# A change to a kernel

A Trainium2 kernel in raw Bass. Each change is traced through the code before it is run; then its result is given, and at the end why.

## The inputs

From the reference program:

~~~python
D_MODEL = 1024
BATCH = 1
SEQ = 256
DEPTH = 1
CHUNK = 64
Q_BLOCK = 128
EPS = 1e-6
D_ATTN = D_MODEL // 2
HEAD_DIM = 64
N_HEADS = D_ATTN // HEAD_DIM
N_IDX_HEADS = 4
IDX_DIM = 64
TOPK_MAX = 256
D_POOL = D_MODEL // 2
POOL_WINDOWS = (2, 4, 8, 16)
N_POOL_GROUPS = len(POOL_WINDOWS)
POOL_GROUP_DIM = D_POOL // N_POOL_GROUPS
N_BRANCH = 2
N_EXPERTS = 32
TOP_K_EXPERTS = 4
D_EXPERT = D_MODEL
SWIGLU_LIMIT = 7.0
SWIGLU_ALPHA = 1.702
_WIDTHS = (D_ATTN, D_ATTN, D_ATTN, N_IDX_HEADS * IDX_DIM, IDX_DIM, N_IDX_HEADS, D_POOL, N_BRANCH * D_MODEL)
D_IN_PROJ = sum(_WIDTHS)
SPLIT_OFFSETS = tuple(int(v) for v in np.cumsum(_WIDTHS)[:-1])
kernel_name = "hybrid_dsa_pool_moe_block"
_drawn_inputs = setup_inputs
def setup_inputs(seed: int = 0) -> dict:
    key = jax.random.key(seed)
    ks = jax.random.split(key, 20)
    f32 = jnp.float32
    nrm = lambda k, shape, s: jax.random.normal(k, shape, f32) * s
    return {
        "x": nrm(ks[0], (BATCH, SEQ, D_MODEL), 1.0),
        "attn_norm_g": 1.0 + nrm(ks[1], (DEPTH, D_MODEL), 0.05),
        "w_in": nrm(ks[2], (DEPTH, D_MODEL, D_IN_PROJ), D_MODEL ** -0.5),
        "q_norm_g": 1.0 + nrm(ks[3], (DEPTH, HEAD_DIM), 0.05),
        "k_norm_g": 1.0 + nrm(ks[4], (DEPTH, HEAD_DIM), 0.05),
        "pool_w": nrm(ks[5], (DEPTH, N_POOL_GROUPS, POOL_GROUP_DIM, POOL_GROUP_DIM), POOL_GROUP_DIM ** -0.5),
        "pool_b": nrm(ks[6], (DEPTH, D_POOL), 0.02),
        "pool_scale": 1.0 + nrm(ks[7], (DEPTH, D_POOL), 0.05),
        "w_branch_attn": nrm(ks[8], (DEPTH, D_ATTN, D_MODEL), D_ATTN ** -0.5),
        "w_branch_pool": nrm(ks[9], (DEPTH, D_POOL, D_MODEL), D_POOL ** -0.5),
        "w_out": nrm(ks[10], (DEPTH, D_MODEL, D_MODEL), D_MODEL ** -0.5),
        "ffn_norm_g": 1.0 + nrm(ks[11], (DEPTH, D_MODEL), 0.05),
        "router_w": nrm(ks[12], (DEPTH, D_MODEL, N_EXPERTS), D_MODEL ** -0.5),
        "router_b": nrm(ks[13], (DEPTH, N_EXPERTS), 0.01),
        "expert_w1": nrm(ks[14], (DEPTH, N_EXPERTS, D_MODEL, 2 * D_EXPERT), D_MODEL ** -0.5),
        "expert_b1": nrm(ks[15], (DEPTH, N_EXPERTS, 2 * D_EXPERT), 0.02),
        "expert_w2": nrm(ks[16], (DEPTH, N_EXPERTS, D_EXPERT, D_MODEL), D_EXPERT ** -0.5),
        "expert_b2": nrm(ks[17], (DEPTH, N_EXPERTS, D_MODEL), 0.02),
    }
def setup_inputs(seed=0):
    import zlib
    import numpy as np
    out = dict(_drawn_inputs(seed))
    spreads = {}
    factors = {'q_norm_g': 4.13, 'k_norm_g': 3.072, 'expert_b1': 5.503, 'expert_b2': 6.362}
    for name, (base, spread) in spreads.items():
        noise = np.random.default_rng([zlib.crc32(name.encode()), seed]).standard_normal(out[name].shape)
        drawn = base * np.exp(spread * noise) if base else spread * noise
        out[name] = __import__('jax').numpy.asarray(drawn.astype(out[name].dtype))
    for name, factor in factors.items():
        out[name] = (out[name] * factor).astype(out[name].dtype)
    return out
~~~

## The kernel

This version passes the check below. Parts that the changes do not touch are left out, as marked.

~~~python
from contextlib import ExitStack
import concourse.bass as bass
from concourse import mybir
F32 = mybir.dt.float32
I32 = mybir.dt.int32
ALU = mybir.AluOpType
ACT = mybir.ActivationFunctionType
AX_X = mybir.AxisListType.X
P = 128
BANK = 512
EPS = 1e-6
CHUNK = 64
TOPK_MAX = 256
POOL_WINDOWS = (2, 4, 8, 16)
# ... lines 15 to 19 left out
TAKEN = -3.0e38
SLOTS = 64
FIRST_SLOTS = 64
def block_kernel(nc, x, attn_norm_g, w_in, q_norm_g, k_norm_g, pool_w, pool_b, pool_scale,
                 w_branch_attn, w_branch_pool, w_out, ffn_norm_g, router_w, router_b,
                 expert_w1, expert_b1, expert_w2, expert_b2, out):
    _, T, D = x.shape
    HD = q_norm_g.shape[1]
    DA = w_branch_attn.shape[1]
    H = DA // HD
    G = len(POOL_WINDOWS)
    E = router_w.shape[2]
    FE = expert_w2.shape[2]
    IH, ID = 4, 64
    TT = T // P
    KD = D // P
    KA = DA // P
# ... lines 37 to 40 left out
    COL_IQ = 3 * DA
    COL_IK = COL_IQ + IH * ID
    COL_IW = COL_IK + ID
    COL_U = COL_IW + IH
    COL_G = COL_U + DA
    W_IDX = COL_U - COL_IQ
    assert T == 2 * P and D == 1024 and DA == BANK and HD == 64 and FE == D and E == 32
    assert P % CHUNK == 0 and 2 * CHUNK == P and TOPK == CHUNK
    (B_IDX, B_K, B_Q, B_V, B_U, B_G0) = range(6)
    B_WA, B_WP, B_WO = B_G0 + 4, B_G0 + 5, B_G0 + 6
    N_BLOCKS = B_WO + 2
    POSITIONS = 6
    RING = 10
    CHUNK_N = 4096
# ... lines 55 to 58 left out
    with ExitStack() as ctx:
# ... lines 60 to 69 left out
        hT = scratch(0, 0, KD * T).rearrange("p (k t) -> p k t", k=KD)
# ... lines 71 to 81 left out
        ikT = scratch(6, 1536, T)
        relu = scratch(6, 1792, IH * KEYS_ALL).rearrange("p (h n) -> p h n", h=IH)
        score = scratch(7, 1280, KEYS_ALL)
        iwT = score[0:IH, 0:T]
        xs = sb("xs", [P, TT, D])
        xn = sb("xn", [P, TT, D])
        work = sb("work", [P, 8, BANK])
        squares, diffT, pooledT, v = (work[:, 0], work[:, 1:3], work[:, 3:5], work[:, 5:7])
        diffT = diffT.rearrange("p a (b t) -> p (a b) t", b=2)
        pooledT = pooledT.rearrange("p a (b t) -> p (a b) t", b=2)
        uT = xn[:, 0, :].rearrange("p (g t) -> p g t", g=G)
        sumT = xn[:, 1, :].rearrange("p (g t) -> p g t", g=G)
        mergedT = [xn[:, tt, :].rearrange("p (k t) -> p k t", k=KD) for tt in range(TT)]
        x1T = work[:, 1:5].rearrange("p a (b t) -> p a b t", b=4)
        hTe, act_e, gate_e, sig_e, lin_e, actT_e = (work[:, i] for i in range(6))
        out_e, rows_e = work[:, 6], work[:, 7]
        g2_rows = work[0:KD // W1_ROWS, 7, 0:W1_ROWS * P]
        pick = sb("pick", [P, TT, SLOTS])
        put = sb("put", [P, TT, 2 * SLOTS])
        putT = sb("putT", [P, TT * P])
        bias_pick = sb("bias_pick", [P, SLOTS])
        mod_e = sb("mod_e", [P, E])
        b1_rows = sb("b1_rows", [P, BANK])
        ident = sb("ident", [P, P])
        ones = sb("ones", [P, P])
        before = sb("before", [P, P])
        slot_id = sb("slot_id", [P, 2 * SLOTS])
        b2_rows = sb("b2_rows", [P, BANK])
# ... lines 110 to 115 stand in the diff
        V_G1, V_PB, V_PS, V_QK, V_G2 = 0, 8, 12, 16, 18
        pool_wsb = sb("pool_wsb", [P, G, P])
        inv_count = sb("inv_count", [P, G, 16])
        top8 = sb("top8", [P, TT, 8])
        stats = sb("stats", [P, 2, 4 * TT])
        head_ss = sb("head_ss", [P, 2 * TT, H])
        eps = sb("eps", [P, 1])
        neg_max = sb("neg_max", [P, TT, H])
        iw = sb("iw", [P, TT, IH])
# ... lines 125 to 132 left out
        weight = sb("weight", [P, TT, 4 * E])
# ... lines 134 to 137 left out
        bank = [ctx.enter_context(nc.psum_tensor(f"bank{i}", [P, BANK], F32)) for i in range(8)]
        acc = bank[0:4]
        ps_gate, ps_lin, ps_out, ps_gather = bank[4:8]
        x_in = [sem(f"x_in{i}") for i in range(TT)]
        small_in = sem("small_in")
        block_in = [sem(f"block_in{i}") for i in range(N_BLOCKS)]
        b2_in = sem("b2_in")
        chunk_in = [sem(f"chunk_in{i}") for i in range(RING)]
        TAIL = ((0, 2), (2, 3), (3, 4))
# ... lines 147 to 154 stand in the diff
            place_ok most_ok result_dve result_act stored bias_ok""".split()
        s = {n: sem(n) for n in names}
        dve_step, act_step, pool_step = sem("dve_step"), sem("act_step"), sem("pool_step")
        pick_ok, gathered, hTe_ok, gemm1, gate_ok, sig_ok, half_ok, glu_ok = (
            sem(n) for n in "pick_ok gathered hTe_ok gemm1 gate_ok sig_ok half_ok glu_ok".split())
        put_ok, put_ps, put_sb, actT_ps, actT_sb, gemm2, out_ok, lin_ok, rows_ok, rowsT_ps = (
            sem(n) for n in "put_ok put_ps put_sb actT_ps actT_sb gemm2 out_ok lin_ok rows_ok rowsT_ps".split())
        acc_done = sem("acc_done")
        f_w, f_pick, f_ps, f_hT, f_g1, f_gate, f_sig, f_lin, f_half, f_glu, f_actT, f_actTs, f_g2, f_out, f_ids, f_rows, f_rowsT = (
            sem("f_" + n) for n in "w pick ps hT g1 gate sig lin half glu actT actTs g2 out ids rows rowsT".split())
        block = ctx.enter_context(nc.Block())
        class Chain:
            def __init__(self, eng, step):
                self.eng, self.step, self.n = eng, step, 0
            def link(self, ins):
                self.n += 1
                ins.then_inc(self.step, 1)
                self.eng.wait_ge(self.step, self.n)
        def at_block(i):
            return ring[:, i % POSITIONS, :]
        def block_w(i, width, rows=KD):
# ... lines 176 to 181 stand in the diff
            return bank[(2 if h % 2 == 0 else 0) + h // 4][:, (h // 2 % 2) * T:(h // 2 % 2 + 1) * T]
        def prob(tt, h):
            return probs[:, h, KEY_AT[tt]:KEY_AT[tt] + KEYS[tt]]
        PROB_JOBS = [[(0, 4 * j + i, 0) for i in range(4)] for j in range(2)] + [
            [(1, 2 * j + i // 2, i % 2) for i in range(4)] for j in range(4)]
        PROB_AT = {u: BANK * j + P * i for j, job in enumerate(PROB_JOBS) for i, u in enumerate(job)}
        GATE_BANK = [2, 3, 4, 5]
# ... lines 189 to 234 left out
        def transpose_put(pe, dst=ps_out):
# ... lines 236 to 238 left out
        def up_bias(pe, first=True):
            for q in range(4):
                dst = (ps_gate, ps_lin)[q // 2][SLOTS * (q % 2):SLOTS * (q % 2 + 1), :]
# ... lines 242 to 244 left out
        def up(pe, w, c, rows=range(W1_ROWS), bias_first=True):
            for a in rows:
                k = c * W1_ROWS + a
                at = (k % 4) * P + (k // 4) * SLOTS
                for q in range(4):
                    dst = (ps_gate, ps_lin)[q // 2][SLOTS * (q % 2):SLOTS * (q % 2 + 1), :]
# ... lines 251 to 285 left out
        def build_bias_pick(e):
            return nc.vector.tensor_copy(bias_pick[:, :], mod_e[:, bass.ds(e, 1)].to_broadcast([P, SLOTS]))
        def rowsT_out():
            gain = vecs[:, V_G2:V_G2 + KD].rearrange("p (h j a) -> p j h a", h=2, a=1).to_broadcast([P, 4, 2, SLOTS])
            return nc.vector.tensor_tensor(hTe.rearrange("p (j h n) -> p j h n", j=4, h=2),
                                           ps_gather[:, :].rearrange("p (j h n) -> p j h n", j=4, h=2), gain, ALU.mult)
        def halves(parity):
            return slice(SLOTS * parity, SLOTS * (parity + 1))
        @block.sync
        def _(sp):
            for tt in range(TT):
                sp.dma_start(xs[:, tt, :], x[0, tt * P:(tt + 1) * P, :]).then_inc(x_in[tt], 16)
            def used(i):
                done, n = {B_IDX: (s["idx_ps"], 2), B_K: (s["k_ps"], TT), B_Q: (s["q_ps"], TT), B_V: (s["v_ps"], TT),
                           B_U: (s["uT_ps"], 2), B_WA: (s["branch_ps"], 2 * TT), B_WP: (s["branch_ps"], 2 * TT),
                           B_WO: (s["out_ps"], 2 * TT + 1)}.get(i, (s["gate_ps"], TT * (i - B_G0 + 1)))
                sp.wait_ge(done, n)
            def load_block(i):
                if i == B_IDX:
                    dst, src = block_w(i, W_IDX), w_in[0][:, COL_IQ:COL_U]
                elif i < B_WA:
                    col = {B_K: DA, B_Q: 0, B_V: 2 * DA, B_U: COL_U}.get(i, COL_G + (i - B_G0) * BANK)
                    dst, src = block_w(i, BANK), w_in[0][:, col:col + BANK]
                elif i == B_WA:
                    dst, src = block_w(i, D, KA), w_branch_attn[0]
                elif i == B_WP:
                    dst, src = block_w(i, D, KA), w_branch_pool[0]
                else:
                    half = i - B_WO
# ... lines 315 to 321 stand in the diff
            def load_w2(e, c):
                n = w2_chunk(e, c)
                sp.dma_start(chunk_slot(n), w2_dram(e, c)).then_inc(chunk_in[n % RING], 16)
            for i in range(N_BLOCKS):
                load_block(i)
            used(B_G0 + 2)
            load_w1(0, 0)
            sp.wait_ge(s["attn_ps"], TT)
# ... lines 330 to 336 left out
            sp.wait_ge(s["mergedT_ps"], 2 * TT)
# ... lines 338 to 342 left out
            def load_chunk(n, src):
                sp.dma_start(chunk_slot(n), src).then_inc(chunk_in[n % RING], 16)
            def load_step(i, j):
                e = i * TURN + j
                sp.wait_ge(chunk_used, e * 4 - 2)
                load_chunk(w1_chunk(j + 1, 0), w1_dram(e + 1, 0))
                sp.wait_ge(gemm1, e)
                load_chunk(w1_chunk(j + 1, 1), w1_dram(e + 1, 1))
                sp.wait_ge(chunk_used, e * 4 - 1)
                load_chunk(w1_chunk(j + 1, 2), w1_dram(e + 1, 2))
                sp.wait_ge(gemm2, e - 1)
                load_chunk(w1_chunk(j + 1, 3), w1_dram(e + 1, 3))
                for c in range(W2_CHUNKS):
                    sp.wait_ge(chunk_used, e * 4 + c)
                    load_chunk(w2_chunk(j, c), w2_dram(e, c))
            for c in range(W1_CHUNKS - 1):
                sp.wait_ge(chunk_used, c + 1)
                load_w1(2, c)
            sp.wait_ge(gemm1, 1)
            load_w1(2, W1_CHUNKS - 1)
            for c in range(W2_CHUNKS):
                sp.wait_ge(chunk_used, 4 + c)
# ... lines 365 to 371 left out
            sp.wait_ge(chunk_used, 4 * e - 2)
            load_w2(e, 0)
            sp.wait_ge(gemm1, e)
            load_w2(e, 1)
            sp.wait_ge(chunk_used, 4 * e - 1)
            load_w1(e + 1, 0)
            sp.wait_ge(gemm2, e - 1)
            load_w1(e + 1, 1)
            sp.wait_ge(chunk_used, 4 * e)
            load_w1(e + 1, 2)
            sp.wait_ge(chunk_used, 4 * e + 1)
            n, src, half = w1_chunk(e + 1, 3), w1_dram(e + 1, 3), CHUNK_N // 2
            sp.dma_start(chunk_slot(n)[:, 0:half], src[:, 0:half]).then_inc(chunk_in[n % RING], 16)
            sp.dma_start(chunk_slot(n)[:, half:CHUNK_N], src[:, half:CHUNK_N]).then_inc(late_in, 16)
            sp.wait_ge(chunk_used, 4 * e + 2)
            load_w2(e + 1, 0)
            sp.wait_ge(gemm1, e + 1)
            n, src = w2_chunk(e + 1, 1), w2_dram(e + 1, 1)
            for i, (a, b) in enumerate(TAIL):
                sp.dma_start(chunk_slot(n)[:, a * D:b * D], src[:, a * D:b * D]).then_inc(tail_in[i], 16)
            sp.wait_ge(s["most_ok"], 1)
            most_reg = sp.value_load(most_i[0:1, 0:1], min_val=0, max_val=T)
            with sp.If(most_reg > FIRST_SLOTS):
                with sp.Fori(0, PASSES) as r:
                    with sp.Fori(0, E) as e:
                        sp.wait_ge(acc_done, (r * E + e) * (2 * TT) + 2 * TT)
                        for c in range(W1_CHUNKS):
                            sp.dma_start(ring[:, c, :], w1_dram(e, c)).then_inc(f_w, 16)
                        for c in range(W2_CHUNKS):
                            sp.dma_start(ring[:, W1_CHUNKS + c, :], w2_dram(e, c)).then_inc(f_w, 16)
            for j in range(2 * TT):
                tt, cols = j // 2, slice((j % 2) * BANK, (j % 2 + 1) * BANK)
                sp.wait_ge((s["result_dve"], s["result_act"])[j % 2], tt + 1)
                sp.dma_start(out[0, tt * P:(tt + 1) * P, cols], xs[:, tt, cols]).then_inc(s["stored"], 16)
            sp.wait_ge(s["stored"], 16 * 2 * TT)
        @block.gpsimd
        def _(pool):
            chain = Chain(pool, pool_step)
            chain.link(nc.gpsimd.memset(ident[:, :], 0.0))
            nc.gpsimd.affine_select(out=ident[:, :], in_=ident[:, :], compare_op=ALU.not_equal, fill=1.0,
                                    base=0, pattern=[[-1, P]], channel_multiplier=1).then_inc(s["ident_ok"], 1)
            chain.link(nc.gpsimd.memset(ones[:, :], 1.0))
            nc.gpsimd.affine_select(out=before[:, :], in_=ones[:, :], compare_op=ALU.is_gt, fill=0.0,
                                    base=0, pattern=[[1, P]], channel_multiplier=-1).then_inc(s["consts"], 1)
            nc.gpsimd.iota(slot_id[:, :], [[0, 2], [1, SLOTS]], base=1, channel_multiplier=0,
                           allow_small_or_imprecise_dtypes=True).then_inc(s["consts"], 1)
            chain.link(nc.gpsimd.iota(inv_count[:, :, :], [[0, G], [1, 16]], base=1, channel_multiplier=0,
                                      allow_small_or_imprecise_dtypes=True))
            for g, w in enumerate(POOL_WINDOWS):
# ... lines 421 to 426 stand in the diff
                sh, w = 1 << j, POOL_WINDOWS[j]
                nc.gpsimd.tensor_copy(dst[:, j:G, 0:sh], src[:, j:G, 0:sh]).then_inc(pool_step, 1)
                chain.n += 1
                chain.link(nc.gpsimd.tensor_tensor(dst[:, j:G, sh:T], src[:, j:G, sh:T], src[:, j:G, 0:T - sh], ALU.add))
                nc.gpsimd.tensor_tensor(diffT[:, j, 0:w], dst[:, j, 0:w], inv_count[:, j, 0:w], ALU.mult).then_inc(pool_step, 1)
                chain.n += 1
                chain.link(nc.gpsimd.tensor_scalar_mul(diffT[:, j, w:T], dst[:, j, w:T], 1.0 / w))
                nc.gpsimd.tensor_tensor(diffT[:, j, :], diffT[:, j, :], uT[:, j, :], ALU.subtract).then_inc(s["diff_ok"], 1)
                src = dst
        @block.scalar
        def _(act):
            chain = Chain(act, act_step)
            act.dma_start(gain_rows[:, :], attn_norm_g[0].rearrange("(k p) -> k p", p=P)).then_inc(s["gain_in"], 16)
            act.wait_ge(s["vec_ok"], 1)
# ... lines 441 to 457 stand in the diff
                act.dma_start(vec_rows[row:row + n, :], src[0].rearrange("(k p) -> k p", p=P)).then_inc(s["vec_row_ok"], 16)
            for row, src in ((V_QK - V_PB, q_norm_g), (V_QK + 1 - V_PB, k_norm_g)):
                act.dma_start(vec_rows[row:row + 1, :].rearrange("a (h d) -> a h d", h=2),
                              src.rearrange("a (h d) -> a h d", h=1).to_broadcast([1, 2, HD])).then_inc(s["vec_row_ok"], 16)
            act.dma_start(rw[:, :, :].rearrange("p (c k) n -> p c (k n)", k=W1_ROWS), router_w[0].rearrange("(c p k) n -> p c (k n)", p=P, k=W1_ROWS)).then_inc(small_in, 16)
            act.dma_start(rb[:, :], router_b.to_broadcast([P, E])).then_inc(small_in, 16)
            for q in range(4):
                act.dma_start(b1_rows[E * q:E * (q + 1), :], expert_b1[0][:, q * BANK:(q + 1) * BANK]).then_inc(small_in, 16)
            act.dma_start(pool_wsb[:, :, :], pool_w[0].rearrange("g c d -> c g d")).then_inc(small_in, 16)
            act.wait_ge(s["idx_ps"], 1)
# ... lines 468 to 502 stand in the diff
            for tt in range(TT):
                act.wait_ge(s["negmax"], tt + 1)
                for h in range(H):
                    nc.scalar.activation(prob(tt, h), prob(tt, h), ACT.Exp, bias=neg_max[:, tt, h:h + 1],
                                         accum_out=den[:, tt, h:h + 1]).then_inc(s["prob_ok"], 1)
            def sigmoid(c, tt):
# ... lines 509 to 515 stand in the diff
            sigmoid(0, 0)
            sigmoid(0, 1)
            for c in (1, 2):
                for j in ((0, 1), (2, 3))[c - 1]:
                    probT_out(j)
                sigmoid(c, 0)
                for j in ((), (4, 5))[c - 1]:
# ... lines 523 to 525 left out
            for b in range(2):
                act.wait_ge(s["pooled_ps"], b + 1)
                for g in (2 * b, 2 * b + 1):
                    chain.link(nc.scalar.activation(pooledT[:, g, :], bank[b][:, (g % 2) * T:(g % 2 + 1) * T], ACT.Identity,
                                                    bias=vecs[:, V_PB + g:V_PB + g + 1]))
                    nc.scalar.activation(pooledT[:, g, :], pooledT[:, g, :], ACT.Copy,
                                         scale=vecs[:, V_PS + g:V_PS + g + 1]).then_inc(s["pooled_sb"], 1)
            sigmoid(3, 1)
            for j in range(2 * TT):
                act.wait_ge(s["mergedT_ps"], j + 1)
                tt, half = j // 2, j % 2
                nc.scalar.copy(mergedT[tt][:, 4 * half:4 * half + 4, :],
                               bank[6 + half][:, :].rearrange("p (k t) -> p k t", k=4)).then_inc(s["mergedT_sb"], 1)
# ... lines 539 to 541 left out
            def square_sum(tt, at, n, dst):
                chain.link(nc.scalar.activation(hTe[:, 0:n], xs[:, tt, at:at + n], ACT.Square, accum_out=dst))
# ... lines 544 to 549 left out
            nc.scalar.activation(rms0, rms0, ACT.Sqrt, bias=part0, scale=1.0 / D).then_inc(s["x1_rms"], 1)
            for b in range(2):
                act.wait_ge(s["x1T_ps"], b + 1)
                nc.scalar.copy(x1T[:, b, :, :], bank[4 + b][:, :].rearrange("p (k t) -> p k t", k=4)).then_inc(s["x1T_act"], 1)
# ... lines 554 to 560 left out
            nc.scalar.copy(x1T[:, 2, :, :], bank[4][:, :].rearrange("p (k t) -> p k t", k=4)).then_inc(s["x1T_act"], 1)
            act.wait_ge(s["x1_ok"], 5)
            square_sum(1, 3 * BANK // 2, BANK // 2, rms1)
            nc.scalar.activation(rms1, rms1, ACT.Sqrt, bias=more1, scale=1.0 / D).then_inc(s["x1_rms"], 1)
            for tt in range(TT):
                act.wait_ge(s["rt_top"], tt + 1)
                nc.scalar.activation(rexp[:, tt, :], logit[:, tt, :], ACT.Exp, bias=rsum[:, tt, 0:1]).then_inc(s["rt_exp"], 1)
            chain.link(nc.scalar.activation(stats[:, 0, 0:1], eps[:, 0:1], ACT.Sigmoid))
            def sigmoid_gate(e):
                act.wait_ge(gate_ok, e + 1)
                nc.scalar.activation(sig_e, gate_e, ACT.Sigmoid, scale=SWIGLU_ALPHA).then_inc(sig_ok, 1)
            def rows_out(e):
                act.wait_ge(gathered, e)
                nc.scalar.copy(rows_e, ps_gather[:, :]).then_inc(rows_ok, 1)
            def actT_out(e):
                act.wait_ge(actT_ps, e + 1)
                nc.scalar.copy(actT_e, ps_gate[:, :]).then_inc(actT_sb, 1)
            def putT_out(e):
                act.wait_ge(put_ps, e + 1)
                nc.scalar.copy(putT[:, :], ps_out[:, 0:T]).then_inc(put_sb, 1)
            def out_out(e):
                act.wait_ge(gemm2, e + 1)
                nc.scalar.copy(out_e, ps_out[:, :]).then_inc(out_ok, 1)
            sigmoid_gate(0)
            act.wait_ge(put_ps, 1)
            nc.scalar.copy(weightT, ps_out[:, T:2 * T]).then_inc(s["weightT_sb"], 1)
# ... lines 587 to 599 left out
            for h in range(2):
                act.wait_ge(gate_ok, E + h)
                nc.scalar.activation(pairs(sig_e, h), pairs(gate_e, h), ACT.Sigmoid, scale=SWIGLU_ALPHA).then_inc(sig_ok, 1)
            for h in range(2):
                act.wait_ge(actT_ps, E + h)
                nc.scalar.copy(actT_e[:, h * 2 * P:(h + 1) * 2 * P], (ps_gate, ps_lin)[h][:, h * 2 * P:(h + 1) * 2 * P]).then_inc(actT_sb, 1)
            out_out(E - 1)
            act.wait_ge(s["most_ok"], 1)
            most_reg = act.value_load(most_i[0:1, 0:1], min_val=0, max_val=T)
            with act.If(most_reg > FIRST_SLOTS):
                with act.Fori(0, PASSES * E) as n:
                    act.wait_ge(f_ps, n + 1)
                    nc.scalar.copy(putT[:, :], ps_out[:, 0:T])
                    nc.scalar.copy(rows_e, ps_gather[:, :]).then_inc(f_rows, 1)
                    act.wait_ge(f_gate, n + 1)
                    nc.scalar.activation(sig_e, gate_e, ACT.Sigmoid, scale=SWIGLU_ALPHA).then_inc(f_sig, 1)
                    act.wait_ge(f_actT, n + 1)
                    nc.scalar.copy(actT_e, ps_gate[:, :]).then_inc(f_actTs, 1)
                    act.wait_ge(f_g2, n + 1)
                    nc.scalar.copy(out_e, ps_out[:, :]).then_inc(f_out, 1)
                act.wait_ge(acc_done, 2 * TT * (PASSES * E + 1))
            for tt in range(TT):
                act.wait_ge(acc_done, 2 * tt + 2)
                nc.scalar.copy(xs[:, tt, BANK:D], acc[2 * tt + 1][:, :]).then_inc(s["result_act"], 1)
        @block.vector
        def _(dve):
            chain = Chain(dve, dve_step)
# ... lines 627 to 643 stand in the diff
            nc.vector.reciprocal(inv_count[:, :, :], inv_count[:, :, :]).then_inc(s["inv_ok"], 1)
            def norm_heads(n, src, dst):
                dve.wait_ge(s["kq_sq"], n + 1)
                nc.vector.tensor_reduce(head_ss[:, n, :], heads(squares), AX_X, ALU.add).then_inc(s["kq_ss"], 1)
                dve.wait_ge(s["kq_rms"], n + 1)
# ... lines 649 to 657 stand in the diff
                chain.link(nc.vector.tensor_scalar(score[:, keys], relu[:, 0, keys], iw[:, tt, 0:1], None, ALU.mult))
                for h in range(1, IH):
                    chain.link(nc.vector.scalar_tensor_tensor(out=score[:, keys], in0=relu[:, h, keys], scalar=iw[:, tt, h:h + 1],
                                                              in1=score[:, keys], op0=ALU.mult, op1=ALU.add))
                chain.link(nc.vector.memset(score[0:CHUNK, keys.stop - CHUNK:keys.stop], INADMISSIBLE))
                for _ in range(TOPK // 8):
                    chain.link(nc.vector.max(top8[:, tt, :], score[:, keys]))
                    chain.link(nc.vector.match_replace(out=score[:, keys], in_to_replace=top8[:, tt, :],
                                                       in_values=score[:, keys], imm_value=TAKEN))
            nc.vector.tensor_scalar(unselected, score, (TAKEN + INADMISSIBLE) / 2, NOT_SELECTED,
                                    ALU.is_gt, ALU.mult).then_inc(s["mask_ok"], 1)
            for tt in range(TT):
                norm_heads(TT + tt, bank[6 + tt][:, :], qn[:, tt, :])
            dve.wait_ge(s["vec_ps"], 2)
            nc.vector.tensor_copy(vecs[:, V_PB:V_G2], bank[4][:, 0:V_G2 - V_PB]).then_inc(s["vec_ok"], 1)
            nc.vector.tensor_copy(vecs[:, V_G2:V_G2 + KD].rearrange("p (c k) -> p k c", k=W1_ROWS),
                                  bank[4][:, V_G2 - V_PB:V_G2 - V_PB + KD].rearrange("p (k c) -> p k c", k=W1_ROWS)).then_inc(s["vec_ok"], 1)
            dve.wait_ge(s["vec_ok"], 4)
            chain.link(nc.vector.tensor_tensor(qk_gain[:, :], vecs[:, V_QK:V_QK + 1], vecs[:, V_QK + 1:V_QK + 2], ALU.mult))
            chain.link(nc.vector.tensor_scalar(qk_gain[:, :], qk_gain[:, :], HD ** -0.5, None, ALU.mult))
            for tt in range(TT):
                dve.wait_ge(s["qT_ps"], tt + 1)
                nc.vector.tensor_scalar(qT[:, :, tt * P:(tt + 1) * P], bank[6 + tt][:, :].rearrange("p (k t) -> p k t", k=KA),
                                        qk_gain[:, 0:1], None, ALU.mult).then_inc(s["qT_sb"], 1)
            dve.wait_ge(s["mask_ok"], 1)
            for tt in range(TT):
                dve.wait_ge(s["logit_ps"], tt + 1)
                for h in range(H):
                    nc.vector.tensor_tensor_reduce(
                        out=prob(tt, h), in0=logit_ps(tt, h), in1=unselected[:, KEY_AT[tt]:KEY_AT[tt] + KEYS[tt]],
                        scale=1.0, scalar=TAKEN, op0=ALU.add, op1=ALU.max, accum_out=max_l[:, tt, h:h + 1]).then_inc(s["masked"], 1)
                dve.wait_ge(s["masked"], H * (tt + 1))
                nc.vector.tensor_scalar(neg_max[:, tt, :], max_l[:, tt, :], -1.0, None, ALU.mult).then_inc(s["negmax"], 1)
            dve.wait_ge(small_in, 16 * 7)
            gain = vecs[:, V_G2:V_G2 + KD].rearrange("p (k a) -> p k a", a=1).to_broadcast([P, KD, E])
            nc.vector.tensor_tensor(rw[:, :, :], rw[:, :, :], gain, ALU.mult).then_inc(s["rw_ok"], 1)
            for tt in range(TT):
                dve.wait_ge(s["prob_ok"], H * (tt + 1))
# ... lines 696 to 698 left out
                nc.vector.tensor_tensor(heads(attn[:, tt, :]), heads(bank[tt][:, :]), inv, ALU.mult).then_inc(s["attn_ok"], 1)
# ... lines 700 to 702 left out
            dve.wait_ge(s["gate_sb"], 4 * TT)
            for j in range(2 * TT):
                tt, half = j // 2, j % 2
                cols = slice(half * BANK, (half + 1) * BANK)
                g_p = gates[:, tt, D + half * BANK:D + (half + 1) * BANK]
                dve.wait_ge(s["branch_ps"], j + 1)
                nc.vector.tensor_tensor(merged[:, tt, cols], bank[2 + 2 * (j % 2)][:, :], gates[:, tt, cols], ALU.mult).then_inc(dve_step, 1)
                chain.n += 1
                chain.link(nc.vector.tensor_tensor(g_p, bank[3 + 2 * (j % 2)][:, :], g_p, ALU.mult))
                nc.vector.tensor_tensor(merged[:, tt, cols], merged[:, tt, cols], g_p, ALU.add).then_inc(s["merge_ok"], 1)
            def add_out(n, tt, cols, ps):
                dve.wait_ge(s["out_ps"], n)
                nc.vector.tensor_tensor(xs[:, tt, cols], xs[:, tt, cols], ps, ALU.add).then_inc(s["x1_ok"], 1)
            def choose(tt):
# ... lines 717 to 720 left out
                nc.vector.scalar_tensor_tensor(out=logit[:, tt, :], in0=bank[(7, 4)[tt]][:, 0:E],
                                               scalar=rstd, in1=rb[:, :], op0=ALU.mult, op1=ALU.add).then_inc(s["logits2_read"], 1)
# ... lines 723 to 728 left out
                nc.vector.tensor_scalar(rsum[:, tt, 0:1], rt8[:, tt, 0:1], -1.0, None, ALU.mult).then_inc(s["rt_top"], 1)
# ... lines 730 to 763 left out
            def glu(e):
# ... lines 765 to 769 left out
                nc.vector.scalar_tensor_tensor(out=lin_e, in0=lin_e, scalar=1.0, in1=gate_e, op0=ALU.add,
                                               op1=ALU.mult).then_inc(half_ok, 1)
                dve.wait_ge(half_ok, e + 1)
                dve.wait_ge(sig_ok, e + 1)
                nc.vector.tensor_tensor(act_e, lin_e, sig_e, ALU.mult).then_inc(glu_ok, 1)
            def glu_last():
# ... lines 776 to 780 left out
                for h in range(2):
                    dve.wait_ge(gate_ok, E + h)
                    dve.wait_ge(lin_ok, E + h)
                    nc.vector.scalar_tensor_tensor(out=pairs(lin_e, h), in0=pairs(lin_e, h), scalar=1.0, in1=pairs(gate_e, h),
                                                   op0=ALU.add, op1=ALU.mult).then_inc(half_ok, 1)
                    dve.wait_ge(half_ok, E + h)
                    dve.wait_ge(sig_ok, E + h)
                    nc.vector.tensor_tensor(pairs(act_e, h), pairs(lin_e, h), pairs(sig_e, h), ALU.mult).then_inc(glu_ok, 1)
# ... lines 789 to 811 left out
            with dve.If(most_reg > FIRST_SLOTS):
                with dve.Fori(0, PASSES) as r:
                    dve.wait_ge(acc_done, r * (2 * TT * E) + 2 * TT)
                    nc.vector.tensor_scalar(slot_id[:, :], slot_id[:, :], float(SLOTS), None, ALU.add).then_inc(f_ids, 1)
                    with dve.Fori(0, E) as e:
# ... lines 817 to 829 left out
                        nc.vector.scalar_tensor_tensor(out=lin_e, in0=lin_e, scalar=1.0, in1=gate_e, op0=ALU.add,
                                                       op1=ALU.mult).then_inc(f_half, 1)
                        dve.wait_ge(f_half, n + 1)
                        dve.wait_ge(f_sig, n + 1)
                        nc.vector.tensor_tensor(act_e, lin_e, sig_e, ALU.mult).then_inc(f_glu, 1)
                dve.wait_ge(acc_done, 2 * TT * (PASSES * E + 1))
            for tt in range(TT):
                dve.wait_ge(acc_done, 2 * tt + 1)
                nc.vector.tensor_copy(xs[:, tt, 0:BANK], acc[2 * tt][:, :]).then_inc(s["result_dve"], 1)
        @block.tensor
        def _(pe):
            pe.wait_ge(s["ident_ok"], 1)
# ... lines 842 to 864 stand in the diff
                    mm = pe.matmul(dst, hT[:, k, tt * P:(tt + 1) * P], w[:, k, :], start=(k == 0), stop=(k == KD - 1))
                mm.then_inc(done, 1)
            pe.wait_ge(block_in[B_K], 16)
            project(B_K, 0, bank[0][:, :], s["k_ps"])
            pe.wait_ge(s["idx_sb"], 2)
            for tt in range(TT):
# ... lines 871 to 877 stand in the diff
                        rows = slice(ID * r, ID * (r + 1))
                        mm = pe.matmul(bank[2 + 2 * tt + r][:, b * KEYS[tt]:(b + 1) * KEYS[tt]], iqT[rows, b, tt * P:(tt + 1) * P],
                                       ikT[rows, 0:KEYS[tt]], start=True, stop=True)
                mm.then_inc(s["dots_ps"], 1)
            pe.wait_ge(s["iw_sb"], 1)
            pe.wait_ge(block_in[B_Q], 16)
            for tt in range(TT):
                project(B_Q, tt, bank[6 + tt][:, :], s["q_ps"])
            pe.wait_ge(block_in[B_V], 16)
            pe.wait_ge(s["relu_ok"], 4)
            def transpose_kq(n):
                src, dst, done = (kn, bank[n], s["kT_ps"]) if n < TT else (qn, bank[4 + n], s["qT_ps"])
                pe.wait_ge(s["kq_norm"], n + 1)
                for j in range(KA):
                    mm = pe.transpose(dst[:, j * P:(j + 1) * P], src[:, n % TT, j * P:(j + 1) * P], ident[:, :])
# ... lines 893 to 895 left out
            pe.wait_ge(s["vec_row_ok"], 16 * 5)
            pe.transpose(bank[4][:, 0:V_G2 - V_PB], vec_rows[:, :], ident[0:V_G2 - V_PB, 0:V_G2 - V_PB])
            for a in range(W1_ROWS):
                at = V_G2 - V_PB + a * W1_CHUNKS
                mm = pe.transpose(bank[4][:, at:at + W1_CHUNKS], every(g2_rows, W1_ROWS, a), ident[0:W1_CHUNKS, 0:W1_CHUNKS])
            mm.then_inc(s["vec_ps"], 1)
            project(B_V, 0, bank[2][:, :], s["v_ps"])
            transpose_kq(2)
            transpose_kq(3)
            project(B_V, 1, bank[3][:, :], s["v_ps"])
            pe.wait_ge(s["kT_sb"], TT)
            pe.wait_ge(s["qT_sb"], TT)
            for tt in range(TT):
                if tt:
                    pe.wait_ge(s["v_sb"], TT)
                for h in range(H):
                    rows = slice(HD * (h % 2), HD * (h % 2 + 1))
                    mm = pe.matmul(logit_ps(tt, h), qT[rows, h // 2, tt * P:(tt + 1) * P], kT[rows, h // 2, 0:KEYS[tt]],
                                   start=True, stop=True)
                mm.then_inc(s["logit_ps"], 1)
            pe.wait_ge(block_in[B_U], 16)
            w = block_w(B_U, BANK)
            for g in range(G):
# ... lines 919 to 921 left out
                if g % 2:
                    mm.then_inc(s["uT_ps"], 1)
            def gate(c, tt):
                n = TT * c + tt
                if tt == 0:
                    pe.wait_ge(block_in[B_G0 + c], 16)
                if n >= 4:
                    pe.wait_ge(s["gate_sb"], n - 3)
# ... lines 930 to 941 left out
            pe.wait_ge(s["masked"], 2 * H)
            gate(0, 0)
            gate(0, 1)
            pe.wait_ge(s["uT_sb"], 2)
            pe.wait_ge(s["prob_ok"], H)
# ... lines 947 to 952 left out
            pe.wait_ge(s["prob_ok"], 2 * H)
# ... lines 954 to 979 left out
            def branches(j):
                tt, half = j // 2, j % 2
# ... lines 982 to 1238 left out
~~~

## The check

Each version is built for the chip and then run in the instruction-level simulator with its race detector on. The run must end, and the outputs must be finite and agree with the reference within bounds. A version can fail by a data race, a semaphore race, a deadlock, NaN or inf, wrong values, a read of memory that it has not written, or a refusal by the build. The simulator fills memory that was never written with NaN and refuses most reads of bytes that still belong to an earlier tile. The race detector takes semaphore waits and drains, with what follows from them, as order. Queue order serves between TensorE's matmuls and transposes, except in the row-tile case below; on another engine it does not order a compute instruction's write after an earlier compute instruction's read, whatever the distance. It also counts as data races, when nothing orders them, two engines on one PSUM bank and 32-partition quadrant, reads included; two matmuls from different row tiles of one tiling mode into one bank and quadrant; and two Pool instructions in which different Q7 cores both read or both write the same 16 partitions, the cores being counted from each operand's start partition. A wait on an engine's compute instruction covers its earlier compute instructions. Most reads of SBUF or PSUM bytes last written under another tensor's name are refused, padding included.

## Change 1, to the kernel above

~~~diff
--- before.py
+++ after.py
@@ -110,6 +110,7 @@
         rw = sb("rw", [P, KD, E])
         rb = sb("rb", [P, E])
         unselected = work[:, 3, 0:KEYS_ALL]
+        inv_row = put[:, :, :].rearrange("p a n -> p (a n)")
         gain_rows = pick[0:8, :, :].rearrange("p a n -> p (a n)")
         vec_rows = putT[0:10, 0:P]
         vecs = sb("vecs", [P, 26])
@@ -147,8 +148,8 @@
         tail_in = [sem(f"tail_in{i}") for i in range(len(TAIL))]
         late_in = sem("late_in")
         chunk_used = sem("chunk_used")
-        names = """gain_in consts inv_ok ident_ok vec_row_ok vec_ps vec_ok x_rms x_norm xT_ps hT_dve hT_act
-            idx_ps iw_ps idx_sb iw_sb k_ps q_ps kq_sq kq_ss kq_rms kq_norm dots_ps relu_ok mask_ok v_ps v_sb kT_ps kT_sb qT_ps qT_sb logit_ps masked negmax prob_ok uT_ps uT_sb
+        names = """gain_in idx_late consts inv_ok ident_ok vec_row_ok vec_ps vec_ok x_ss x_rms x_inv inv_diag inv_ps inv_row xT_ps hT_dve hT_act
+            idx_ps ik_sb iw_ps idx_sb iw_sb k_ps q_ps kq_sq kq_ss kq_rms kq_norm dots_ps relu_ok mask_ok v_ps v_sb kT_ps kT_sb qT_ps qT_sb logit_ps masked negmax prob_ok uT_ps uT_sb
             gate_ps gate_sb probT_ps probT_sb attn_ps attn_ok attnT_ps attnT_sb diff_ok
             pooled_ps pooled_sb branch_ps merge_ok mergedT_ps mergedT_sb out_ps x1_ok x1_rms
             x1T_ps x1T_act x1T_dve rw_ok logits2_ps rt_top rt_exp rt_ok weight_ok logits2_read weightT_ps weightT_sb first_pick place_ps
@@ -176,6 +177,14 @@
             return at_block(i)[:, 0:rows * width].rearrange("p (k n) -> p k n", k=rows)
         def heads(ap):
             return ap.rearrange("p (h d) -> p h d", h=H)
+        def inv_rms(tt):
+            return stats[:, 0, TT + tt:TT + tt + 1]
+        def inv_dot(tt):
+            return stats[:, 0, 2 * TT + tt:2 * TT + tt + 1]
+        def inv_iw(tt):
+            return stats[:, 0, 3 * TT + tt:3 * TT + tt + 1]
+        def eps_heads(tt):
+            return stats[:, 1, 2 * TT + 2 + tt:2 * TT + 3 + tt]
         def logit_ps(tt, h):
             if tt == 0:
                 return bank[4 + h % 2][:, (h // 2) * P:(h // 2 + 1) * P]
@@ -315,7 +324,12 @@
                     dst, src = block_w(i, D, KD // 2), w_out[0][half * D // 2:(half + 1) * D // 2, :]
                 if i >= POSITIONS:
                     used(i - POSITIONS)
-                sp.dma_start(dst, src.rearrange("(k p) n -> p k n", p=P)).then_inc(block_in[i], 16)
+                src = src.rearrange("(k p) n -> p k n", p=P)
+                if i == B_IDX:
+                    sp.dma_start(dst[:, 0:KD // 2, :], src[:, 0:KD // 2, :]).then_inc(block_in[i], 16)
+                    sp.dma_start(dst[:, KD // 2:KD, :], src[:, KD // 2:KD, :]).then_inc(s["idx_late"], 16)
+                else:
+                    sp.dma_start(dst, src).then_inc(block_in[i], 16)
             def load_w1(e, c):
                 n = w1_chunk(e, c)
                 sp.dma_start(chunk_slot(n), w1_dram(e, c)).then_inc(chunk_in[n % RING], 16)
@@ -421,6 +435,11 @@
                 nc.gpsimd.tensor_scalar_min(inv_count[:, g, :], inv_count[:, g, :], float(w)).then_inc(s["consts"], 1)
             pool.wait_ge(s["uT_sb"], 2)
             pool.wait_ge(s["inv_ok"], 1)
+            pool.wait_ge(s["inv_row"], 1)
+            for g in range(G):
+                nc.gpsimd.tensor_tensor(uT[:, g, :], uT[:, g, :], inv_row, ALU.mult).then_inc(pool_step, 1)
+                chain.n += 1
+            pool.wait_ge(pool_step, chain.n)
             src = uT
             for j in range(G):
                 dst = (sumT, diffT)[j % 2]
@@ -441,17 +460,17 @@
             chain.link(nc.scalar.activation(stats[:, 0, 0:1], eps[:, 0:1], ACT.Sqrt))
             for tt in range(TT):
                 act.wait_ge(x_in[tt], 16)
-                chain.link(nc.scalar.activation(work[:, 1 + 2 * tt:3 + 2 * tt, :].rearrange("p a n -> p (a n)"), xs[:, tt, :],
-                                                ACT.Square, accum_out=stats[:, 0, tt:tt + 1]))
+                nc.scalar.activation(work[:, 1 + 2 * tt:3 + 2 * tt, :].rearrange("p a n -> p (a n)"), xs[:, tt, :],
+                                     ACT.Square, accum_out=stats[:, 0, tt:tt + 1]).then_inc(s["x_ss"], 1)
+                act.wait_ge(s["x_ss"], tt + 1)
                 nc.scalar.activation(stats[:, 0, TT + tt:TT + tt + 1], stats[:, 0, tt:tt + 1], ACT.Sqrt,
                                      bias=eps[:, 0:1], scale=1.0 / D).then_inc(s["x_rms"], 1)
             act.wait_ge(s["vec_ok"], 2)
-            for tt in range(TT):
-                act.wait_ge(s["xT_ps"], 2 * tt + 2)
-                for j in range(4):
-                    k = 4 + j
-                    nc.scalar.activation(hT[:, k, tt * P:(tt + 1) * P], bank[2 * tt + 1][:, j * P:(j + 1) * P], ACT.Copy,
-                                         scale=vecs[:, V_G1 + k:V_G1 + k + 1]).then_inc(s["hT_act"], 1)
+            act.wait_ge(s["xT_ps"], 2 * TT)
+            for j in range(4):
+                k = 4 + j
+                nc.scalar.activation(hT[:, k, P:T], bank[2 * TT - 1][:, j * P:(j + 1) * P], ACT.Copy,
+                                     scale=vecs[:, V_G1 + k:V_G1 + k + 1]).then_inc(s["hT_act"], 1)
             act.dma_start(g2_rows, ffn_norm_g[0].rearrange("(c n) -> c n", n=W1_ROWS * P)).then_inc(s["vec_row_ok"], 16)
             for col, src, n in ((V_PB, pool_b, 4), (V_PS, pool_scale, 4)):
                 row = col - V_PB
@@ -468,35 +487,35 @@
             nc.scalar.copy(iqT[:, :, :], bank[4][:, :].rearrange("p (b t) -> p b t", b=2)).then_inc(s["idx_sb"], 1)
             act.wait_ge(s["idx_ps"], 2)
             nc.scalar.copy(iwT, bank[5][ID:ID + IH, 0:T]).then_inc(s["idx_sb"], 1)
-            for r in range(2):
-                nc.scalar.copy(ikT[ID * r:ID * (r + 1), :], bank[5][0:ID, 0:T]).then_inc(s["idx_sb"], 1)
             act.wait_ge(s["iw_ps"], 1)
-            nc.scalar.mul(iw[:, :, :], bank[6][:, 0:TT * IH].rearrange("p (a h) -> p a h", a=TT), IH ** -0.5).then_inc(s["iw_sb"], 1)
-            def square_heads(n, src):
+            act.wait_ge(s["x_inv"], 3 * TT)
+            for tt in range(TT):
+                nc.scalar.activation(iw[:, tt, :], bank[6][:, tt * IH:(tt + 1) * IH], ACT.Copy, scale=inv_iw(tt)).then_inc(s["iw_sb"], 1)
+            def square_heads(n, src, tt):
                 if n:
                     act.wait_ge(s["kq_ss"], n)
                 nc.scalar.activation(squares, src, ACT.Square).then_inc(s["kq_sq"], 1)
                 act.wait_ge(s["kq_ss"], n + 1)
-                nc.scalar.activation(head_ss[:, n, :], head_ss[:, n, :], ACT.Sqrt, bias=eps[:, 0:1],
+                nc.scalar.activation(head_ss[:, n, :], head_ss[:, n, :], ACT.Sqrt, bias=eps_heads(tt),
                                      scale=1.0 / HD).then_inc(s["kq_rms"], 1)
             for tt in range(TT):
                 act.wait_ge(s["k_ps"], tt + 1)
-                square_heads(tt, bank[tt][:, :])
+                square_heads(tt, bank[tt][:, :], tt)
             for tt in range(TT):
                 act.wait_ge(s["dots_ps"], tt + 1)
                 for r in range(2):
                     src = bank[2 + 2 * tt + r][:, 0:2 * KEYS[tt]].rearrange("p (b n) -> p b n", b=2)
                     dst = relu[:, r:IH:2, KEY_AT[tt]:KEY_AT[tt] + KEYS[tt]]
-                    nc.scalar.activation(dst, src, ACT.Relu, scale=ID ** -0.5).then_inc(s["relu_ok"], 1)
+                    nc.scalar.activation(dst, src, ACT.Relu, scale=inv_dot(tt)).then_inc(s["relu_ok"], 1)
             for tt in range(TT):
                 act.wait_ge(s["q_ps"], tt + 1)
-                square_heads(TT + tt, bank[6 + tt][:, :])
+                square_heads(TT + tt, bank[6 + tt][:, :], tt)
             for tt in range(TT):
                 act.wait_ge(s["kT_ps"], tt + 1)
                 nc.scalar.copy(kT[:, :, tt * P:(tt + 1) * P], bank[tt][:, :].rearrange("p (k t) -> p k t", k=KA)).then_inc(s["kT_sb"], 1)
             for tt in range(TT):
                 act.wait_ge(s["v_ps"], tt + 1)
-                nc.scalar.copy(v[:, tt, :], bank[2 + tt][:, :]).then_inc(s["v_sb"], 1)
+                nc.scalar.activation(v[:, tt, :], bank[2 + tt][:, :], ACT.Copy, scale=inv_rms(tt)).then_inc(s["v_sb"], 1)
             for b in range(2):
                 act.wait_ge(s["uT_ps"], b + 1)
                 nc.scalar.copy(uT[:, 2 * b:2 * b + 2, :], bank[6 + b][:, :].rearrange("p (g t) -> p g t", g=2)).then_inc(s["uT_sb"], 1)
@@ -509,7 +528,7 @@
                 n = TT * c + tt
                 act.wait_ge(s["gate_ps"], n + 1)
                 nc.scalar.activation(gates[:, tt, c * BANK:(c + 1) * BANK], bank[GATE_BANK[n % 4]][:, :],
-                                     ACT.Sigmoid).then_inc(s["gate_sb"], 1)
+                                     ACT.Sigmoid, scale=inv_rms(tt)).then_inc(s["gate_sb"], 1)
             def probT_out(j):
                 act.wait_ge(s["probT_ps"], j + 1)
                 nc.scalar.copy(probsT[:, j * BANK:(j + 1) * BANK], bank[6 + j % 2][:, :]).then_inc(s["probT_sb"], 1)
@@ -627,17 +646,28 @@
             nc.vector.memset(eps[:, :], EPS).then_inc(s["vec_ok"], 1)
             dve.wait_ge(s["vec_ps"], 1)
             nc.vector.tensor_copy(vecs[:, V_G1:V_PB], ps_out[:, V_G1:V_PB]).then_inc(s["vec_ok"], 1)
-            for tt in range(TT):
+            gain = vecs[:, V_G1:V_G1 + KD].rearrange("p (k a) -> p k a", a=1).to_broadcast([P, KD, P])
+            dve.wait_ge(s["vec_ok"], 2)
+            def scale_xT(tt, b):
+                dve.wait_ge(s["xT_ps"], 2 * tt + b + 1)
+                nc.vector.tensor_tensor(hT[:, 4 * b:4 * b + 4, tt * P:(tt + 1) * P], bank[2 * tt + b][:, :].rearrange("p (k t) -> p k t", k=4),
+                                        gain[:, 4 * b:4 * b + 4, :], ALU.mult).then_inc(s["hT_dve"], 1)
+            def invert_rms(tt):
                 dve.wait_ge(s["x_rms"], tt + 1)
-                chain.link(nc.vector.reciprocal(stats[:, 0, TT + tt:TT + tt + 1], stats[:, 0, TT + tt:TT + tt + 1]))
-                nc.vector.tensor_scalar(xn[:, tt, :], xs[:, tt, :], stats[:, 0, TT + tt:TT + tt + 1], None, ALU.mult).then_inc(s["x_norm"], 1)
-            dve.wait_ge(s["vec_ok"], 2)
-            for tt in range(TT):
-                dve.wait_ge(s["xT_ps"], 2 * tt + 1)
-                gain = vecs[:, V_G1:V_G1 + 4].rearrange("p (k a) -> p k a", a=1).to_broadcast([P, 4, P])
-                nc.vector.tensor_tensor(hT[:, 0:4, tt * P:(tt + 1) * P], bank[2 * tt][:, :].rearrange("p (k t) -> p k t", k=4),
-                                        gain, ALU.mult).then_inc(s["hT_dve"], 1)
+                chain.link(nc.vector.reciprocal(inv_rms(tt), inv_rms(tt)))
+                nc.vector.tensor_scalar(weight[:, tt, :], ident[:, :], inv_rms(tt), None, ALU.mult).then_inc(s["inv_diag"], 1)
+            scale_xT(0, 0)
+            scale_xT(0, 1)
             dve.wait_ge(s["ident_ok"], 1)
+            invert_rms(0)
+            scale_xT(1, 0)
+            invert_rms(1)
+            for tt in range(TT):
+                nc.vector.tensor_scalar(inv_dot(tt), inv_rms(tt), ID ** -0.5, None, ALU.mult).then_inc(s["x_inv"], 1)
+                nc.vector.tensor_scalar(inv_iw(tt), inv_rms(tt), IH ** -0.5, None, ALU.mult).then_inc(s["x_inv"], 1)
+                nc.vector.tensor_scalar(eps_heads(tt), stats[:, 0, tt:tt + 1], EPS / D, EPS * EPS, ALU.mult, ALU.add).then_inc(s["x_inv"], 1)
+            dve.wait_ge(s["inv_ps"], 1)
+            nc.vector.tensor_copy(inv_row, bank[7][:, 0:T]).then_inc(s["inv_row"], 1)
             chain.link(nc.vector.tensor_reduce(mod_e[:, :], ident[:, :].rearrange("p (q e) -> p e q", q=4), AX_X, ALU.add))
             build_bias_pick(0).then_inc(s["bias_ok"], 1)
             dve.wait_ge(s["consts"], 2 + G)
@@ -649,9 +679,13 @@
                 chain.link(nc.vector.reciprocal(head_ss[:, n, :], head_ss[:, n, :]))
                 inv = head_ss[:, n, :].rearrange("p (h a) -> p h a", a=1).to_broadcast([P, H, HD])
                 nc.vector.tensor_tensor(heads(dst), heads(src), inv, ALU.mult).then_inc(s["kq_norm"], 1)
+            dve.wait_ge(s["inv_row"], 1)
+            dve.wait_ge(s["idx_ps"], 2)
+            for r in range(2):
+                nc.vector.tensor_tensor(ikT[ID * r:ID * (r + 1), :], bank[5][0:ID, 0:T], inv_row[0:ID, :], ALU.mult).then_inc(s["ik_sb"], 1)
             for tt in range(TT):
                 norm_heads(tt, bank[tt][:, :], kn[:, tt, :])
-            dve.wait_ge(s["iw_sb"], 1)
+            dve.wait_ge(s["iw_sb"], TT)
             for tt in range(TT):
                 keys = slice(KEY_AT[tt], KEY_AT[tt] + KEYS[tt])
                 dve.wait_ge(s["relu_ok"], 2 * tt + 2)
@@ -842,23 +876,39 @@
             pe.wait_ge(s["gain_in"], 16)
             pe.transpose(ps_out[:, V_G1:V_PB], gain_rows[:, :], ident[0:8, 0:8]).then_inc(s["vec_ps"], 1)
             for tt in range(TT):
-                pe.wait_ge(s["x_norm"], tt + 1)
+                pe.wait_ge(x_in[tt], 16)
                 for b in range(2):
                     for j in range(4):
-                        mm = pe.transpose(bank[2 * tt + b][:, j * P:(j + 1) * P], xn[:, tt, (4 * b + j) * P:(4 * b + j + 1) * P], ident[:, :])
+                        mm = pe.transpose(bank[2 * tt + b][:, j * P:(j + 1) * P], xs[:, tt, (4 * b + j) * P:(4 * b + j + 1) * P], ident[:, :])
                     mm.then_inc(s["xT_ps"], 1)
-            pe.wait_ge(s["hT_dve"], TT)
-            pe.wait_ge(s["hT_act"], 4 * TT)
-            pe.wait_ge(s["vec_ok"], 2)
+            def index(dst, cols, tt, half):
+                w = block_w(B_IDX, W_IDX)
+                for k in range(half * KD // 2, (half + 1) * KD // 2):
+                    mm = pe.matmul(dst, w[:, k, cols], hT[:, k, tt * P:(tt + 1) * P], start=(k == 0), stop=(k == KD - 1), skip_group_check=True)
+                return mm
+            def index_all(tt, half):
+                for b in range(2):
+                    mm = index(bank[4][:, b * T + tt * P:b * T + (tt + 1) * P], slice(b * P, (b + 1) * P), tt, half)
+                if tt == TT - 1 and half == 1:
+                    mm.then_inc(s["idx_ps"], 1)
+                mm = index(bank[5][0:ID + IH, tt * P:(tt + 1) * P], slice(IH * ID, W_IDX), tt, half)
+                if tt == TT - 1 and half == 1:
+                    mm.then_inc(s["idx_ps"], 1)
+            pe.wait_ge(s["hT_dve"], 1)
             pe.wait_ge(block_in[B_IDX], 16)
-            w = block_w(B_IDX, W_IDX)
-            for b in range(2):
-                for k in range(KD):
-                    mm = pe.matmul(bank[4][:, b * T:(b + 1) * T], w[:, k, b * P:(b + 1) * P], hT[:, k, :], start=(k == 0), stop=(k == KD - 1))
-            mm.then_inc(s["idx_ps"], 1)
-            for k in range(KD):
-                mm = pe.matmul(bank[5][0:ID + IH, 0:T], w[:, k, IH * ID:W_IDX], hT[:, k, :], start=(k == 0), stop=(k == KD - 1))
-            mm.then_inc(s["idx_ps"], 1)
+            index_all(0, 0)
+            pe.wait_ge(s["hT_dve"], 2)
+            pe.wait_ge(s["idx_late"], 16)
+            index_all(0, 1)
+            pe.wait_ge(s["hT_dve"], 3)
+            index_all(1, 0)
+            pe.wait_ge(s["hT_act"], 4)
+            pe.wait_ge(s["consts"], 1)
+            pe.wait_ge(s["inv_diag"], TT)
+            for tt in range(TT):
+                mm = pe.matmul(bank[7][:, tt * P:(tt + 1) * P], ones[:, :], weight[:, tt, :], start=True, stop=True)
+            mm.then_inc(s["inv_ps"], 1)
+            index_all(1, 1)
             def project(i, tt, dst, done):
                 w = block_w(i, BANK)
                 for k in range(KD):
@@ -871,7 +921,7 @@
                 mm = pe.transpose(bank[6][:, tt * IH:(tt + 1) * IH], iwT[:, tt * P:(tt + 1) * P], ident[0:IH, 0:IH])
             mm.then_inc(s["iw_ps"], 1)
             project(B_K, 1, bank[1][:, :], s["k_ps"])
-            pe.wait_ge(s["idx_sb"], 4)
+            pe.wait_ge(s["ik_sb"], 2)
             for tt in range(TT):
                 for b in range(2):
                     for r in range(2):
~~~

### Trace

1. The hunks, in order.
 - `inv_row`: a [128, 256] view of `put`.
 - Names: `x_norm` goes; `idx_late x_ss x_inv inv_diag inv_ps inv_row ik_sb` arrive.
 - Helpers `inv_rms`, `inv_dot`, `inv_iw`, `eps_heads`: columns of `stats`.
 - SP: block B_IDX is split into two DMAs, on `block_in[0]` and `idx_late`.
 - Pool: `uT` is multiplied by `inv_row`.
 - ACT: `x_ss`; `hT_act` falls from 8 increments to 4; the `ikT` copies go; `iw` becomes two activations, each raising `iw_sb`; the bias `eps_heads` for the roots of the squares; scales for relu, v and gates.
 - DVE: `scale_xT`, `invert_rms`, diagonals in `weight`, `x_inv` (6 increments), `inv_row` out of bank 7, `ikT` out of bank 5, and a wait of `iw_sb` for TT.
 - PE: transposes of raw `xs`; index matmuls split by token tile and half of k into banks 4 and 5; `inv_ps` into bank 7; `ik_sb` replaces `idx_sb` 4.

2. Columns of `stats`, shape [128, 2, 8] with TT = 2. `inv_rms` takes 2 and 3, `inv_dot` 4 and 5, `inv_iw` 6 and 7 in row 0; `eps_heads` takes 6 and 7 in row 1. All fit and none overlap. `weight[:, tt, :]` has 4·32 = 128 columns, equal to `ident`. The `put` view has 2·128 = 256 columns. These close.

3. Is the algebra kept? With raw x, a head's mean square is larger by ss/D + EPS. `eps_heads` is `ss * (EPS / D) + EPS * EPS`, which is EPS·(ss/D + EPS), so the ratio of the head to its root is unchanged. Relu commutes with the positive per-query `inv_dot`; `ikT` takes the key factor from `inv_row`; v and gates take the token factor. `ones.T @ diag` puts inv of token t in column t on every partition. The formulas close.

4. hT production. DVE writes k 0..3 and 4..7 of tile 0 (`hT_dve` 1 and 2) and k 0..3 of tile 1 (3); ACT writes k 4..7 of tile 1 (`hT_act` 4). PE waits 1, 2, 3 and 4 before the matching `index_all` calls. `block_in` 16 precedes k 0..3 and `idx_late` 16 precedes k 4..7. Is `gain` ready? `dve.wait_ge(s["vec_ok"], 2)` precedes `scale_xT`. No access lacks a wait here.

5. Does the wait graph contain a cycle? `inv_diag` needs `x_rms`, the raw transposes and `ident_ok`, none of which depends on the index matmuls. `inv_ps` is raised before `index_all(1, 1)`. DVE copies `inv_row`, then waits for `idx_ps` 2, which PE raises without waiting for it. ACT's `x_inv` 6 is reached on DVE before the `inv_ps` wait. No cycle appears.

6. Accumulation in bank 4. `index_all(0, 0)` runs b = 0, k 0..3 into columns 0:128 with `start=(k == 0)`, then b = 1, k 0..3 into columns 256:384, also with a start. Do the first group's bits survive until `index_all(0, 1)`? The Trainium skill's PSUM page states that a first matmul clears the written-bits of the whole 2 KiB bank on its quadrants, and that an open group's next matmul without the flag then overwrites its partial sum. So b = 0, k = 4 finds clear bits and replaces the sum of k 0..3; k 5..7 add. Columns 256:384 keep their bits, since no start comes between. Tile 1 repeats this: the start for b = 1 clears columns 128:256 before `index_all(1, 1)`.
 Index heads 0 and 1 (block b = 0 of `iqT`) therefore use half the contraction. `skip_group_check=True` does not change the bits. This yields finite, wrong index scores and a different choice of keys. Bank 5 has one open group at a time, and tile 0 is finished before tile 1 starts, so it is sound.

7. Bank 6 and `iw_sb`. PE transposes `iwT` into `bank[6]` columns 0:4 and 4:8, then raises `iw_ps`. ACT now runs
 `for tt in range(TT): nc.scalar.activation(iw[:, tt, :], bank[6][:, tt * IH:(tt + 1) * IH], ...).then_inc(s["iw_sb"], 1)`.
 For tt = 0 it reads columns 0:4 and brings `iw_sb` to 1; for tt = 1 it reads columns 4:8 and brings it to 2. PE keeps `pe.wait_ge(s["iw_sb"], 1)`, and `project(B_Q, 0, bank[6][:, :], s["q_ps"])` then writes all 512 columns of bank 6. A wait for 1 covers the first activation only. Does another wait cover the second?
 - `ik_sb` 2 comes from DVE, whose `ikT` writes wait for `inv_row` and `idx_ps`; DVE's wait of `iw_sb` for TT stands after `norm_heads`, later than `ik_sb`.
 - `idx_sb` 2 is raised by ACT instructions before the activations.
 - `block_in[B_Q]` is a plain load with index 2 < POSITIONS, hence without `used`.
 - `relu_ok` 4 would cover it, but PE waits for that after both B_Q projections.
 Nothing orders ACT's read of bank 6, tt = 1, before PE's write to the same bank and bytes. The old single `nc.scalar.mul` made a wait of 1 sufficient. This is an unordered read and write, and a PSUM bank conflict as well.

8. Bank 7: `inv_ps` is written there, DVE reads it into `inv_row`, and PE writes it again in `project(B_Q, 1, ...)`. PE's `ik_sb` 2 follows the `inv_row` copy on DVE, and a wait covers that engine's earlier instructions. Banks 4 and 5 before the dots: ACT's reads are covered by `idx_sb` 2 and DVE's by `ik_sb` 2. Banks 0 to 3: covered by `hT_dve` 3 and `hT_act` 4. These close.

9. `score` aliases `iwT`. DVE writes `score` after `iw_sb` 2, which follows `iw_ps`, hence the PE reads. The Pool products on `uT` write separate g slices and are waited on through `pool_step`. `consts` 1 follows the linked `ones` memset, so `ones` is written before its matmul. The `ikT` write for r = 1 takes one PSUM and one SBUF input, both starting at partition 0, which the Vector page's rules permit. The lines defining `rms0` and `part0` are left out; nothing rests on them.

10. Ranking. Step 7 is a missing order that holds on every schedule as far as semaphore waits go, and it is met at the first Q projection in the run. Step 6 gives wrong index scores, but these show only when outputs are compared at the end. The race should be reported first: a data race on bank 6 between ACT's second `iw` activation and PE's Q projection, with wrong values behind it.

Verdict before the run: it fails with a data race (chance of passing: 4 in 100).

### Result

The version failed with a data race.

~~~text
PsumBankConflict: PSUM bank conflict (core 0): PE WRITE(bank6) and the earlier Activation READ(bank6) both use PSUM bank 6, partitions 0-31, and nothing orders them: the earlier instruction is Activation instruction #26 and engine PE is only synchronized with Activation instructions through #25.
Prior Instruction I-569 : ACT Activation out=[dt.float32@iw_set+4:[[8, 128], [1, 4]]] in=[dt.float32@bank6_set+4:[[512, 128], [1, 4]], 0, dt.float32@stats_set+7:[[16, 128], [1, 1]], 0] func=ActivationFunctionType.Copy  update:S[iw_sb]++1
Current Instruction I-1596 :  PE Matmult wait:S[block_in2]>=16 out=[dt.float32@bank6_set:[[512, 128], [1, 512]]] in=[dt.float32@ring_set+8192:[[40960, 128], [1, 512]], dt.float32@ring_set+24576:[[40960, 128], [1, 128]]] start_tensor_calc=True stop_tensor_calc=False tile_size=(128, 128) tile_position=(0, 0) 
~~~

## Trying a fix

Step 7: I-569, Activation #26, is the second `iw` read of `bank6`; PE's count of 1 covers #25, and I-1596 is Q's first matmul. PE must wait for TT. Step 6's `bank[4]` start is also mended: only b = 0 may clear the bits.

~~~diff
--- before.py
+++ after.py
@@ -882,12 +882,12 @@
                         mm = pe.transpose(bank[2 * tt + b][:, j * P:(j + 1) * P], xs[:, tt, (4 * b + j) * P:(4 * b + j + 1) * P], ident[:, :])
                     mm.then_inc(s["xT_ps"], 1)
-            def index(dst, cols, tt, half):
+            def index(dst, cols, tt, half, clear=True):
                 w = block_w(B_IDX, W_IDX)
                 for k in range(half * KD // 2, (half + 1) * KD // 2):
-                    mm = pe.matmul(dst, w[:, k, cols], hT[:, k, tt * P:(tt + 1) * P], start=(k == 0), stop=(k == KD - 1), skip_group_check=True)
+                    mm = pe.matmul(dst, w[:, k, cols], hT[:, k, tt * P:(tt + 1) * P], start=(clear and k == 0), stop=(k == KD - 1), skip_group_check=True)
                 return mm
             def index_all(tt, half):
                 for b in range(2):
-                    mm = index(bank[4][:, b * T + tt * P:b * T + (tt + 1) * P], slice(b * P, (b + 1) * P), tt, half)
+                    mm = index(bank[4][:, b * T + tt * P:b * T + (tt + 1) * P], slice(b * P, (b + 1) * P), tt, half, b == 0)
                 if tt == TT - 1 and half == 1:
                     mm.then_inc(s["idx_ps"], 1)
@@ -930,5 +930,5 @@
                                        ikT[rows, 0:KEYS[tt]], start=True, stop=True)
                 mm.then_inc(s["dots_ps"], 1)
-            pe.wait_ge(s["iw_sb"], 1)
+            pe.wait_ge(s["iw_sb"], TT)
             pe.wait_ge(block_in[B_Q], 16)
             for tt in range(TT):
~~~

TT counts both `iw` activations, so PE's Q projection follows both reads of bank 6. In bank 4 the b = 0 start clears the bank; b = 1 then finds clear bits and overwrites, and both open sums survive into the second half. A tile's start comes after the previous tile's sums are complete. The added wait makes no cycle, since ACT needs only earlier PE work. The main risk is a further fault, perhaps around left-out lines, hidden by the race. Chance of passing: 82 in 100.

The patched version passed the check.

The run confirms that the patched version has the order on bank 6 and values within bounds; it was not run on a chip. The patch cures the race and adds no order beyond that need. It gives up no part of the change. The edits to the starts in bank 4 were not tested alone, so no run shows that they were needed. The forecast's "ACT needs only earlier PE work" leaves out that ACT also waits for DVE's `x_inv`; that count needs no PE work later than the raw transposes, so there is still no cycle.

## Why change 1 failed

In the kernel before the change, a single `nc.scalar.mul` read columns 0:8 and raised `iw_sb` once, so the wait for 1 covered the whole read. The rule, from the check and the Trainium skill's PSUM page, is that two engines on one bank and quadrant must be ordered. A chip is exposed too: that page states that an overlap raises a collision error and that colliding reads return wrong data.

The trace in hindsight. Step 7 decided it, with the exact pair in the message. Step 6 was not run to an outcome of its own: the race stopped the failing version first, and the patched version mended both at once. It rests on the PSUM page's rule for the written-bits. The pass agrees with that reading, but does not show what the old starts would have given.

To carry over. When one instruction that raises a semaphore is split into several that each raise it, check every wait on that semaphore, on each engine: its count must reach the last part that the work after it needs, unless another wait or a drain, or what follows from them, already orders that part. A wait that frees a PSUM bank for reuse is one such place.
